# A change to a kernel

A Trainium2 kernel in Tile. Each change is traced through the code before it is run; then its result is given, and at the end why.

## The inputs

From the reference program:

~~~python
D_MODEL = 2048
BATCH = 1
SEQ = 256
DEPTH = 1
GLA_HEADS = 4
GLA_KEY_DIM = D_MODEL // 2
GLA_VAL_DIM = D_MODEL
GLA_HEAD_K = GLA_KEY_DIM // GLA_HEADS
GLA_HEAD_V = GLA_VAL_DIM // GLA_HEADS
GK_RANK = 16
GATE_LOGIT_NORMALIZER = 16.0
GLA_CHUNK = 64
DIFF_HEAD_DIM = 64
DIFF_HEADS = D_MODEL // (2 * DIFF_HEAD_DIM)
DIFF_QK_DIM = DIFF_HEADS * 2 * DIFF_HEAD_DIM
DIFF_VAL_DIM = DIFF_HEADS * 2 * DIFF_HEAD_DIM
Q_BLOCK = 128
SPLIT_SIZES = (
    GLA_KEY_DIM,
    GLA_KEY_DIM,
    GLA_VAL_DIM,
    GLA_VAL_DIM,
    GK_RANK,
    DIFF_QK_DIM,
    DIFF_QK_DIM,
    DIFF_VAL_DIM,
    DIFF_VAL_DIM,
    D_MODEL,
    D_MODEL,
)
N_IN = 4 * GLA_KEY_DIM // 2 + 2 * GLA_VAL_DIM + GK_RANK + 2 * DIFF_QK_DIM + 2 * DIFF_VAL_DIM + 2 * D_MODEL
EPS = 1e-6
kernel_name = "gla_diffattn_gated_hybrid"
_drawn_inputs = setup_inputs
def setup_inputs(seed: int = 0) -> dict:
    key = jax.random.key(seed)
    ks = jax.random.split(key, 13)
    f32 = jnp.float32
    x = jax.random.normal(ks[0], (BATCH, SEQ, D_MODEL), f32)
    pre_norm_g = 1.0 + 0.02 * jax.random.normal(ks[1], (DEPTH, D_MODEL), f32)
    post_norm_g = 1.0 + 0.02 * jax.random.normal(ks[2], (DEPTH, D_MODEL), f32)
    w_in = jax.random.normal(ks[3], (DEPTH, D_MODEL, N_IN), f32) * D_MODEL ** -0.5
    gla_gk_w2 = jax.random.normal(ks[4], (DEPTH, GK_RANK, GLA_KEY_DIM), f32) * GK_RANK ** -0.5
    gla_gk_b = 0.1 * jax.random.normal(ks[5], (DEPTH, GLA_KEY_DIM), f32)
    gla_norm_g = 1.0 + 0.02 * jax.random.normal(ks[6], (DEPTH, GLA_HEAD_V), f32)
    diff_lambda = 0.1 * jax.random.normal(ks[7], (DEPTH, 4, DIFF_HEAD_DIM), f32)
    diff_norm_g = 1.0 + 0.02 * jax.random.normal(ks[8], (DEPTH, 2 * DIFF_HEAD_DIM), f32)
    w_branch_a = jax.random.normal(ks[9], (DEPTH, GLA_VAL_DIM, D_MODEL), f32) * GLA_VAL_DIM ** -0.5
    w_branch_b = jax.random.normal(ks[10], (DEPTH, DIFF_VAL_DIM, D_MODEL), f32) * DIFF_VAL_DIM ** -0.5
    w_out = jax.random.normal(ks[11], (DEPTH, D_MODEL, D_MODEL), f32) * D_MODEL ** -0.5
    return {"x": x, "pre_norm_g": pre_norm_g, "post_norm_g": post_norm_g, "w_in": w_in,
            "gla_gk_w2": gla_gk_w2, "gla_gk_b": gla_gk_b, "gla_norm_g": gla_norm_g,
            "diff_lambda": diff_lambda, "diff_norm_g": diff_norm_g,
            "w_branch_a": w_branch_a, "w_branch_b": w_branch_b, "w_out": w_out}
def setup_inputs(seed=0):
    import zlib
    import numpy as np
    out = dict(_drawn_inputs(seed))
    spreads = {}
    factors = {}
    for name, (base, spread) in spreads.items():
        noise = np.random.default_rng([zlib.crc32(name.encode()), seed]).standard_normal(out[name].shape)
        drawn = base * np.exp(spread * noise) if base else spread * noise
        out[name] = __import__('jax').numpy.asarray(drawn.astype(out[name].dtype))
    for name, factor in factors.items():
        out[name] = (out[name] * factor).astype(out[name].dtype)
    return out
~~~

## The kernel

This version passes the check below. Parts that the changes do not touch are left out, as marked.

~~~python
from contextlib import ExitStack
import concourse.bass as bass
from concourse import mybir
from concourse._compat import with_exitstack
F32 = mybir.dt.float32
F32R = mybir.dt.float32r
BF16 = mybir.dt.bfloat16
U8 = mybir.dt.uint8
AF = mybir.ActivationFunctionType
ALU = mybir.AluOpType
AX = mybir.AxisListType
P = 128
D = 2048
S = 256
KT = D // P
EPS = 1e-6
LAM_INIT = 0.2
LEVELS = (1, 2, 4, 8, 16, 32, 64)
VG = (416, 416, 416, 416, 400)
RANK = 16
AHEAD = 3
LONG_FROM = 12
LANES = 3
X_LOADS = {0: (2, 2), 1: (4, 4), 2: (8, 4), 3: (12, 4)}
ROWS = {"two": 2, "tok": 4, "chan": KT}
WARM = 10
PRODUCTS = (1, 3, 2, 5, 6, 7, 4)
SETS = 10
MERGE = (0, 1, 6, 7)
GLA_GATES = (8, 9)
LEAD = 11
LINKS = {(3, 1): ("a", 0), (2, 0): ("a", 1), (7, 1): ("b", 0), (4, 0): ("b", 1)}
RAWS_AT = ((4, 1, 0), (2, 0, 1), (5, 1, 0))
PAIRS = [(g, pair) for g in range(4) for pair in range(2)]
EARLY = 3
PARTNERED = ((2, 1), (5, 1), (6, 0), (6, 1), (7, 0), (7, 1))
MORE_PARTNERS = ((0, 1, 0), (0, 1, 1), (0, 3, 1), (0, 5, 0))
SPILL_AT = (3, 0, 0)
PACE = {"linear": 1.5, "pairs": 1.75}
BIG = 16
SPARE = 2
MORE = 16
BRIDGE = 512
PUT_OFF = 6
LATE = (1, 5, 3, 6, 2, 7, 4)
LATE_COLS = ((0, 512), (1536, 1024))
LATE_ORDER = ".....p.p..pp.p.pp.p.p.pp.p.pp" ".pp.pp.p.pp.p.p.pp.p.pp"
BRANCH_COLS = (512, 0)
BRANCH_ORDER = ".p.p.p.p.pp.pp.pp.p.p.p..p"
HALF_SETS = ("ys0", "os0", "os1")
PARTS = ((0, 768, 0), (1024, 1664, 1), (1664, 2048, 0), (768, 1024, 1))
ENDS = ((0, 256, 0), (256, 768, 0), (1536, 2048, 0), (768, 1024, 0))
TURNED = (1024, 1536)
def chunk_plan():
    plan = [("v0", "two", "w_in", [(6144, RANK), (2048, 2 * VG[0] - RANK)])]
    at = 2 * VG[0] - RANK
# ... lines 57 to 84 left out
def tiles_of(n, kind):
    if kind == "set":
        return [(8 * i + 4 * t, 4, 512 * j, 512) for i in range(2) for j in range(2) for t in range(2)]
    if kind == "half":
        return [(4 * i, 4, 512 * j, 512) for i in range(2) for j in range(2)]
    if kind == "late":
        return [(r, 4, 0, n) for r in (8, 12)]
    return [(r, ROWS[kind], 0, n) for r in range(0, KT, ROWS[kind])]
def phase_steps():
    keys = ["v4"] + [f"{name}{hf}{c}" for hf in range(2) for name in ("k", "q") for c in range(4)]
    keys += [f"{name}{g}{c}" for g, pair in PAIRS[:EARLY] for name in ("dq", "dk") for c in (2 * pair, 2 * pair + 1)]
    other = [(key, r, h) for key in keys for r in range(4 if key == "v4" else 1) for h in range(2)]
    slots = [(s, prod, t) for s in range(SETS) for prod in PRODUCTS for t in range(2)]
    mixed = []
    for slot in slots:
        mixed += [("set", *slot, h) for h in range(2)]
        s, prod, t = slot
        for _ in range(((prod, t) in PARTNERED) + (slot in MORE_PARTNERS)):
            mixed.append(other.pop(0))
    return mixed + other
def half_set_steps(name):
    steps = []
    for prod in LATE:
        r = {1: 0, 2: 2}.get(prod)
        steps += [("part", name, prod, h) if r is None else (name, r, h) for h in range(2)]
    return steps
def branch_steps():
    plain = [("y03", r, h) for r in (2, 3) for h in range(2)]
    plain += [(f"y1{g}", r, h) for g in range(2) for r in range(2) for h in range(2)]
    parts = half_set_steps("ys0")
    return [(plain, parts)[n == "p"].pop(0) for n in BRANCH_ORDER]
def late_steps():
    plain = [(f"y1{g}", r, h) for g in (2, 3) for r in range(4) for h in range(2)]
    plain += [(f"o{g}", r, h) for r in range(2) for g in range(2) for h in range(2)]
    parts = half_set_steps("os0") + half_set_steps("os1")
    return [(plain, parts)[n == "p"].pop(0) for n in LATE_ORDER]
@with_exitstack
def hybrid_kernel(ctx: ExitStack, tc, xt, xn, preg, postg, w, w2, gkb, glag, lamv, diffg, ident_d, causal_d, lmask_d, out):
    nc = tc.nc
    pe, act, dve, pool, sp = nc.tensor, nc.scalar, nc.vector, nc.gpsimd, nc.sync
    const = ctx.enter_context(tc.tile_pool(name="const", bufs=1))
    wpool = ctx.enter_context(tc.tile_pool(name="wpool", bufs=3))
    big = ctx.enter_context(tc.tile_pool(name="big", bufs=BIG))
    spare = ctx.enter_context(tc.tile_pool(name="spare", bufs=SPARE))
    dram = ctx.enter_context(tc.tile_pool(name="dram", bufs=1, space=bass.MemoryType.DRAM))
    psum = ctx.enter_context(tc.tile_pool(name="psum", bufs=4, space=bass.MemoryType.PSUM))
    joint = ExitStack()
    blocks = joint.enter_context(tc.tile_pool(name="blocks", bufs=2))
    pools = [joint.enter_context(tc.tile_pool(name="first", bufs=2))]
    count = [0]
    def u(shape, name, dtype=F32):
        count[0] += 1
        return big.tile(shape, dtype, tag="u", name=f"{name}_{count[0]}")
    def u3(shape, name, dtype=F32):
        count[0] += 1
        return spare.tile(shape, dtype, tag="u3", name=f"{name}_{count[0]}")
    def u2(shape, name, dtype=F32):
        count[0] += 1
        return pools[1].tile(shape, dtype, tag="u2", name=f"{name}_{count[0]}")
    def sm(shape, name, dtype=F32, bufs=2):
        count[0] += 1
        return pools[0].tile(shape, dtype, tag=name, name=f"{name}_{count[0]}", bufs=bufs)
    def t2(shape, name):
        count[0] += 1
        return pools[0].tile(shape, F32, tag="t2", name=f"{name}_{count[0]}", bufs=4 if len(pools) == 1 else 12)
    def spill(t, name):
        count[0] += 1
        d = dram.tile(list(t.shape), t.dtype, name=f"{name}_{count[0]}")
        tc.keep_in_program_order(pool.dma_start(d, t))
        return d
    def fetch(d, name, make, queue=pool):
        t = make(list(d.shape), name, d.dtype)
        tc.keep_in_program_order(queue.dma_start(t, d))
        return t
    def ps(tag):
        count[0] += 1
        return psum.tile([P, 512], F32, tag=tag, name=f"{tag}_{count[0]}")
    def f32(ap):
        return ap.bitcast(F32)
    at = {}
    off = 0
    for key, kind, _, cols in chunk_plan():
        at[key] = []
        for _, rows, _, n in tiles_of(sum(c for _, c in cols), kind):
            at[key].append((off, rows * n))
            off += P * rows * n
    def halves_of(*keys):
        return [(key, r, h) for key in keys for r in range(len(at[key])) for h in range(2)]
    def heads_order(pairs):
        return halves_of(*(f"{name}{g}{c}" for g, pair in pairs for name in ("dq", "dk") for c in (2 * pair, 2 * pair + 1)))
# ... lines 175 to 181 left out
    def weights(key, r):
        a, size = at[key][r]
        return w[a : a + P * size].rearrange("(p n) -> p n", p=P), size
    def block(s, i, t):
        return weights(f"set{s}", 2 * i + t)[0]
    def link(s, name, t):
        count[0] += 1
        c = blocks.tile([P, 2048], F32, tag="chain", name=f"{name}_{count[0]}", bufs=6)
        i = (pool if s else sp).dma_start(c, block(s, {"a": 0, "b": 3}[name], t))
        if s:
            tc.keep_in_program_order(i)
        chain[s, name, t] = c
# ... lines 194 to 212 left out
        def accumulate(name, i):
            tc.keep_in_program_order(pool.dma_start(chain[s, name, i][:, c], block(s, 1, i)[:, c], accum_op=ALU.add))
# ... lines 215 to 225 left out
    def part_link(s, name, make=u2):
        first, second = {"b": (3, None), "f": (3, 1), "e": (1, 0)}[name]
        for h in range(2):
            c = slice(1024 * h, 1024 * h + 1024)
            t = chain[s, name, h] = make([P, 1024], f"part_{name}")
            tc.keep_in_program_order(sp.dma_start(t, weights(s, first)[0][:, c]))
            if second is not None:
                tc.keep_in_program_order(pool.dma_start(t, weights(s, second)[0][:, c], accum_op=ALU.add))
# ... lines 234 to 244 left out
    def part_follow(e):
        if e[0] == "part" and e[2] == 5:
            s, h, other = e[1], e[3], chain[e[1], "b", e[3]]
        elif e[0] in HALF_SETS and e[1] == 2:
            s, h = e[0], e[2]
            other = raws[e[0], 2][:, 1024 * h : 1024 * h + 1024]
        else:
            return
        t = chain[s, "e", h]
        dve.tensor_tensor(out=t, in0=t, in1=other, op=ALU.add)
    def load(j):
        key, r, h = seq[j]
        src, size = weights(key, r)
# ... lines 258 to 264 left out
        raw = raws[key, r] = wpool.tile([P, 2048], F32, tag="raw", name=f"raw_{count[0]}")
# ... lines 266 to 272 left out
    def emit_plain(j, key, r, h):
        n = at[key][r][1] // 2
        if key == "v0":
            if j:
                prep_x(j)
            if 6 <= j < 14:
                square_x(j - 6)
        alive[0] -= h
        return raws[key, r][:, n * h : n * h + n]
# ... lines 282 to 287 left out
    def load_next(done):
        j = max(loaded[0], done)
        while j < len(seq) and not (len(seq[j]) == 3 and seq[j][2] == 0):
            j += 1
        if j < len(seq) and alive[0] < 3:
            load(j)
            loaded[0] = j + 1
    def emit_half():
# ... lines 296 to 313 left out
        elif any(j in r and (j - r.start) % 4 == 3 for r in (long_lead, long_lead_a)):
            hi_t, lo_t = u3([P, 1024], "hi", F32R), u3([P, 1024], "lo", F32R)
        else:
            hi_t = wpool.tile([P, 1024], F32R, tag="hi", name=f"hi_{j}")
            lo_t = wpool.tile([P, 1024], F32R, tag="lo", name=f"lo_{j}")
# ... lines 319 to 335 left out
    def take(key):
        j = used[0]
        used[0] += 1
        while emitted[0] < min(j + 1 + AHEAD + (j in long_lead or j in long_lead_a), len(seq)):
            emit_half()
        e, hi, lo = ready.pop(j)
        assert key in (e, e[0]), (e, key)
        return hi, lo
    xs = [u([P, 2, 2, S], "xs", F32R) for _ in range(8)]
    preg_s = const.tile([P, KT], F32, name="preg_s")
    xraw = [u([P, 4, S], "xraw") for _ in range(4)]
    def load_x(kt, n, queue=sp):
        tc.keep_in_program_order(queue.dma_start(xraw[kt // 4][:, kt % 4 : kt % 4 + n, :], xt[:, kt : kt + n, :]))
    tc.keep_in_program_order(act.dma_start(preg_s, preg))
    load_x(0, 2)
    act.preload_act_table_set("natural_log_exp_and_others")
    def x_ops(kt):
        return xs[kt // 2][:, kt % 2, 0, :], xs[kt // 2][:, kt % 2, 1, :]
    def prep_x(kt):
        i, j = kt // 4, kt % 4
        src = xraw[i][:, j, :]
        g = preg_s[:, kt : kt + 1]
        hi, lo = x_ops(kt)
        for i in (
            act.activation(hi, src, AF.Copy, scale=g),
            dve.scalar_tensor_tensor(out=lo, in0=src, scalar=g, in1=f32(hi), op0=ALU.mult, op1=ALU.subtract),
        ):
            if kt < 2:
                tc.keep_in_program_order(i)
    ssum = t2([P, 512], "ssum")
    def square_x(i):
        src = xraw[i // 2][:, 2 * (i % 2) : 2 * (i % 2) + 2, :].rearrange("p a t -> p (a t)")
        t = t2([P, 512], "xsq") if i else ssum
        tc.keep_in_program_order(act.activation(t, src, AF.Square))
        if i:
            dve.tensor_tensor(out=ssum, in0=ssum, in1=t, op=ALU.add)
    ident = const.tile([P, P], F32, name="ident")
    causal = const.tile([P, 3, P], F32, name="causal")
    lmask = const.tile([P, len(LEVELS) + 2, S], U8, name="lmask")
    gkb_s = const.tile([P, 8], F32, name="gkb_s")
    glag_s = const.tile([P, 4], F32, name="glag_s")
    diffg_s = const.tile([P, 1], F32, name="diffg_s")
    lam_s = sm([P, 4, 64], "lam_s", bufs=1)
    w2_tile = [blocks.tile([P, 8, P], F32, tag="s2h", name="w2_raw", bufs=1).rearrange("p a t -> p (a t)")]
# ... lines 380 to 384 left out
        for t, src in ((gkb_s, gkb), (glag_s, glag), (diffg_s, diffg), (causal, causal_d)):
# ... lines 386 to 395 left out
    ones = const.tile([P, P], F32, name="ones")
# ... lines 397 to 400 left out
    for _ in range(WARM):
        pe.matmul(warm[:, :BRIDGE], ones_b[:, :P], ones_b, start=True, stop=True)
    rstd = const.tile([P, 2], F32, name="rstd")
    half_rstd = const.tile([P, 2], F32, name="half_rstd")
    minus_half = const.tile([P, 2], F32, name="minus_half")
    minus_rstd = const.tile([P, 2], F32, name="minus_rstd")
    const.tile([P, 22], F32, name="margin")
    rstd_bc = const.tile([P, S], F32, name="rstd_bc")
    neg_lam = const.tile([P, 1], F32, name="neg_lam")
    neg_scale = const.tile([P, 2, 2], F32, name="neg_scale")
    score_scale = const.tile([P, 2], F32, name="score_scale")
    gla_eps = const.tile([P, 2], F32, name="gla_eps")
    neg_diffg = const.tile([P, 1], F32, name="neg_diffg")
    neg_half = const.tile([P, 8], F32, name="neg_half")
    pool.memset(neg_half, -0.5)
    def rsqrt(dst, src):
        pool.tensor_tensor(out=dst, in0=src, in1=neg_half[:, : src.free_size()], op=ALU.pow)
    def norm():
        bank = ps("bg")
# ... lines 420 to 433 left out
    def norm_row():
        bank = ps("bg")
        for b in range(2):
            diag = sm([P, P], "diag")
            dve.tensor_scalar(out=diag, in0=ident, scalar1=rstd[:, b : b + 1], scalar2=None, op0=ALU.mult)
            pe.matmul(bank[:, P * b : P * b + P], ones, diag, start=True, stop=True)
        dve.tensor_copy(rstd_bc, bank[:, :S])
    def lam():
        late = tc.keep_in_program_order
        prod = sm([P, 2, 64], "lamp", bufs=1)
        for i in range(2):
            late(dve.tensor_tensor(out=prod[:, i, :], in0=lam_s[:, 2 * i, :], in1=lam_s[:, 2 * i + 1, :], op=ALU.mult))
        dots = sm([P, 2], "lamd", bufs=1)
        dve.tensor_reduce(out=dots, in_=prod, op=ALU.add, axis=AX.X)
        late(act.activation(dots, dots, AF.Exp))
        dve.tensor_scalar(out=neg_lam, in0=dots[:, 1:2], scalar1=dots[:, 0:1], scalar2=-LAM_INIT, op0=ALU.subtract, op1=ALU.add)
        dve.tensor_scalar(out=diffg_s, in0=diffg_s, scalar1=1.0 - LAM_INIT, scalar2=None, op0=ALU.mult)
        dve.tensor_scalar(out=neg_diffg, in0=diffg_s, scalar1=-1.0, scalar2=None, op0=ALU.mult)
    def x_pair(kt):
        return xs[kt // 2][:, kt % 2].rearrange("p i t -> p (i t)")
    tasks = []
    ts, heads = {}, {}
    DONE = object()
# ... lines 457 to 459 left out
    def advance(some):
        with tc.issue_after(latest[0]):
            for task in some:
                r = next(task, DONE)
                (eager.add if r == "go" else eager.discard)(task)
                if r is DONE:
                    tasks.remove(task)
    def pump(n=1):
        advance(tasks[:n])
    def pump_eager():
        advance([task for task in tasks[:2] if task in eager])
# ... lines 471 to 473 left out
    def tick(part):
        if pinned[0] or not ts:
            return
        beat[0] += part
        pace = PACE["pairs" if "out" in done else "linear"]
        if beat[0] > pace - 0.01:
            beat[0] -= pace
            beats[0] += 1
            pump(LANES)
    def product(out, pairs, first, last, **kw):
        for n, (lhs, rhs) in enumerate(pairs):
            i = pe.matmul(out, lhs, rhs, start=first and n == 0, stop=last and n == len(pairs) - 1, **kw)
        return i.ins
    def first_joint():
        n = VG[0]
        banks = [[ps(tag), ps(tag)] for tag in ("mm", "bg")]
# ... lines 490 to 506 left out
    def mm(*args, **kw):
        i = pe.matmul(*args, **kw)
        return tc.keep_in_program_order(i) if pinned[0] else i
    def half_tile(banks, n, q, ops, hi, lo, begin=0):
        for w, parts in ((hi, (0, 1)), (lo, (0,))):
            for j in range(2):
                kt = 2 * q + j
                a = ops(kt)
                for b in range(2):
                    for part in parts:
                        first, last = kt == begin and w is hi and part == 0, kt == KT - 1 and w is lo
                        i = mm(banks[b][:, :n], a[part][:, P * b : P * b + P], w[:, n * j : n * j + n], start=first, stop=last)
            latest[0] = i.ins
            tick(2 / 3 if w is hi else 1 / 3)
    edge = [False]
    def token_major(key, n, ops, step=1, upto=KT // 2):
        banks = [ps("mm"), ps("mm")]
        for q in range(upto):
            edge[0] = q in (0, KT // 2 - 2, KT // 2 - 1)
            half_tile(banks, n, q, ops, *take(key))
            if not ts:
                pump(step)
        return banks
# ... lines 530 to 544 left out
    def channel_major(key):
        o = ps("mm")
        for h in range(2):
            half_channel(o, h, *take(key))
        return o[:, :S], o[:, S:]
    def gate(bank, b, dst):
        act.activation(dst, bank, AF.Silu, scale=rstd[:, b : b + 1])
    def split_out(bank, hi, lo, gain):
        act.activation(hi, bank, AF.Copy, scale=gain)
        dve.scalar_tensor_tensor(out=lo, in0=bank, scalar=gain, in1=f32(hi), op0=ALU.mult, op1=ALU.subtract)
    vh, vl = [None] * 4, [None] * 4
    vspill = [None] * 4
    lr = const.tile([P, 2, P], F32, name="lr")
    pool.memset(lr, 0.0)
    ones_r = const.tile([P, P], F32R, name="ones_r")
    def lend(tag, name, dtype=F32):
        count[0] += 1
        return blocks.tile([P, 8, P], dtype, tag=tag, name=f"{name}_{count[0]}", bufs=1).rearrange("p a t -> p (a t)")
# ... lines 563 to 572 left out
        bank = ps("bg")
# ... lines 574 to 609 left out
    def evacuate(start, banks, n, lo):
        c0 = start
        while lo < n:
# ... lines 613 to 621 left out
            if c + m == 512:
                vspill[h] = spill(vh[h], "vh"), spill(vl[h], "vl")
            lo += m
            c0 += m
    def first_groups(banks):
        for g in range(2):
            evacuate(VG[0] * g - RANK * g, banks[g], VG[0], RANK * (1 - g))
            if g == 0:
                for b in range(2):
                    for i in range(4):
                        act.activation(lr[:, b, 32 * i : 32 * i + RANK], banks[0][b][:, :RANK], AF.Copy, scale=rstd[:, b : b + 1])
    sums = {}
    put_off = []
    def sum_operands():
# ... lines 636 to 641 left out
        for n in range(2):
            count[0] += 1
            temps.append(blocks.tile([P, 2, 8, P], F32, tag="chain", name=f"temp_{count[0]}", bufs=6))
        r1, s2, s4 = (temps[n // 2][:, n % 2] for n in range(3))
        def part(i, j, q):
            return xraw[2 * j + q][:, :, P * i : P * i + P]
        def rows(t, q):
            return t[:, 4 * q : 4 * q + 4]
        def split(name, t):
            hi, lo = (blocks.tile([P, 8, P], F32R, tag=f"{name}{e}", name=f"{name}{e}", bufs=1) for e in "hl")
            act.activation(hi, t, AF.Copy)
            dve.tensor_tensor(out=lo, in0=t, in1=f32(hi), op=ALU.subtract)
            sums[name] = hi, lo
# ... lines 655 to 665 left out
        def last_sum():
            r3 = temps[1][:, 1]
            for q in range(2):
                dve.tensor_tensor(out=rows(r3, q), in0=part(0, 0, q), in1=part(1, 0, q), op=ALU.subtract)
            split("r3", r3)
        put_off.append(last_sum)
    def late():
        norm_row()
        yield
        lam()
        yield
    tasks.append(load_constants())
    first_groups(first_joint())
    tasks.append(late())
    tasks.append(forget_gate())
    tasks.append(sum_operands())
    start = 2 * VG[0] - RANK
    for g in (2, 3):
        evacuate(start, token_major(f"v{g}", VG[g], x_ops, 2), VG[g], 0)
        start += VG[g]
    while tasks:
        pump()
    gspill = [None] * (2 * SETS)
    def head_part(t, o, o2, scaled):
        act.activation(t, o2, AF.Copy)
        dve.tensor_tensor(out=t, in0=o, in1=t, op=ALU.add)
        if scaled:
            dve.tensor_tensor(out=t, in0=t, in1=rstd_bc, op=ALU.mult)
    def split_spill(t):
        hi = t2([P, 2, S], "dh")
        act.activation(hi.bitcast(F32R), t, AF.Copy)
        dve.tensor_tensor(out=t, in0=t, in1=hi, op=ALU.subtract)
        count[0] += 1
        d = dram.tile([P, 2, 2, S], F32, name=f"heads_{count[0]}")
        for i, part in enumerate((hi, t)):
            tc.keep_in_program_order(pool.dma_start(d[:, i], part))
        return d
    def others():
        banks = [ps("bg"), ps("bg")]
        for q in range(KT // 2):
            half_tile(banks, VG[4], q, x_ops, *take("v4"))
            if q == KT // 2 - 1:
                evacuate(start, banks, VG[4], 0)
            yield
        bc = rstd_bc.rearrange("p (b t) -> p b t", b=2)
        for hf in range(2):
            for name in ("k", "q"):
                part = u([P, 2, 4, P], name)
                for c in range(4):
                    o = ps("bg")
                    for h in range(2):
                        half_channel(o, h, *take(f"{name}{hf}{c}"))
                        if h:
                            o1, o2 = (t.rearrange("p (b t) -> p b t", b=2) for t in (o[:, :S], o[:, S:]))
                            t = part[:, :, c, :]
                            act.activation(t, o2, AF.Copy)
                            dve.tensor_tensor(out=t, in0=o1, in1=t, op=ALU.add)
                            if name == "k":
                                dve.tensor_tensor(out=t, in0=t, in1=bc, op=ALU.mult)
                            if c == 3:
                                ts[name, hf] = spill(part, name)
                        yield
        for g, pair in PAIRS[:EARLY]:
            for name in ("dq", "dk"):
                t = t2([P, 2, S], name)
                for c in range(2):
                    o = ps("bg")
                    for h in range(2):
                        half_channel(o, h, *take(f"{name}{g}{2 * pair + c}"))
                        if h:
                            head_part(t[:, c, :], o[:, :S], o[:, S:], name == "dk")
                            if c:
                                heads[g, pair, name] = split_spill(t)
                        yield
    def operand(prod, kt):
        if prod in (1, 2, 4):
            i, j = {1: (0, 0), 2: (0, 1), 4: (1, 1)}[prod]
            return [t[:, P * i : P * i + P] for t in x_ops(8 * j + kt)]
        return [t[:, kt, :] for t in sums[{3: "s4", 5: "r1", 6: "s2", 7: "r3"}[prod]]]
    owed = []
    def settle_owed():
        while owed:
            n, t, name = owed.pop(0)
            gspill[n] = spill(t, name)
    def block_products(s):
        x = ps("mm")
        bank = {1: x, 6: x, 7: x, 4: x}
        kept, halves = {}, {}
        seeded = s > 0
        def right_done(b):
            dst = halves["r"][:, b, :]
            if s in MERGE:
                act.activation(dst, dst, AF.Tanh, scale=minus_half[:, b : b + 1])
            else:
                act.activation(dst, dst, AF.Silu, scale=minus_rstd[:, b : b + 1])
        def left_done(b, src):
            if s in MERGE:
                act.activation(halves["l"][:, b, :], src, AF.Tanh, scale=half_rstd[:, b : b + 1])
            elif s in GLA_GATES:
                gate(src, b, halves["l"][:, b, :])
            else:
                act.activation(halves["l"][:, b, :], src, AF.Copy, scale=rstd[:, b : b + 1])
        for prod in PRODUCTS:
            if prod not in bank:
                bank[prod] = ps("mm")
            out = bank[prod]
            for t in range(2):
                for h in range(2):
# ... lines 774 to 776 left out
                    for w, parts in ((hi, (0, 1)), (lo, (0,))):
                        for j in range(2):
                            kt = 4 * t + 2 * h + j
                            a = operand(prod, kt)
                            for part in parts:
                                first = prod not in ((6, 7, 2, 4) if seeded else (6, 7, 4)) and kt == 0 and w is hi and part == 0
                                last = kt == 7 and w is lo
                                i = mm(out, a[part], w[:, 512 * j : 512 * j + 512], start=first, stop=last, skip_group_check=out is x or prod == 2)
                    latest[0] = i.ins
                    if t and h:
                        if prod == 1 and seeded:
                            bank[2] = ps("mm")
                            act.activation(bank[2], x, AF.Copy)
                        elif prod in (1, 5):
                            kept[prod] = t2([P, 512], f"p{prod}")
                            act.activation(kept[prod], out, AF.Copy)
# ... lines 793 to 795 left out
                        if prod == 6:
                            halves["r"] = u([P, 2, 512], "gr")
                            with tc.high_priority(offset=100):
                                dve.tensor_tensor(out=halves["r"][:, 0, :], in0=x, in1=kept[3], op=ALU.add)
                            right_done(0)
                        if prod == 2:
                            halves["l"] = u([P, 2, 512], "gl")
                            if not seeded:
                                dve.tensor_tensor(out=halves["l"][:, 0, :], in0=out, in1=kept[1], op=ALU.add)
                            left_done(0, out if seeded else halves["l"][:, 0, :])
                        if prod == 7:
                            with tc.high_priority(offset=100):
                                dve.tensor_tensor(out=halves["r"][:, 1, :], in0=x, in1=kept[5], op=ALU.add)
                            right_done(1)
# ... lines 810 to 820 left out
    for n, step in enumerate(phase_steps()):
# ... lines 822 to 832 left out
    more = ctx.enter_context(tc.tile_pool(name="more", bufs=MORE))
    pools[:] = ctx.enter_context(tc.tile_pool(name="small", bufs=2)), more
    att = [None, None]
    def view(t, off, *dims):
        base = t[:, 0:1] if len(t.shape) == 2 else t.rearrange("p a b c -> p (a b c)")[:, 0:1]
        return bass.AP(base.tensor, base.offset + off, [list(base.ap[0])] + [list(d) for d in dims])
    def gla_scores(hf):
# ... lines 840 to 850 left out
        def add_pairs(dst, src, n):
            dst = dst.rearrange("p (g t) -> p g t", t=n)
            src = src.rearrange(pairs, i=2, t=n)
            dve.tensor_tensor(out=dst, in0=src[:, :, 0, :], in1=src[:, :, 1, :], op=ALU.add)
# ... lines 855 to 864 left out
        for n, m in enumerate(LEVELS):
# ... lines 866 to 900 left out
            else:
                for h in range(2):
                    o = bank[:, :S].rearrange("p (b h t) -> p b h t", b=2, h=2)[:, :, h, :]
                    for i in range(2):
                        c = 2 * h + i
                        pe.matmul(o, xk[:, P * c : P * c + P], xq.rearrange("p (b c t) -> p b c t", b=2, c=4)[:, :, c, :], start=i == 0, stop=i == 1)
            dims = ((256 - m, 2), (2 * m, P // m), (1, m))
            dve.copy_predicated(view(aall, m, *dims), lmask[:, n, :].rearrange("p (b s m) -> p b s m", b=2, m=m), bank[:, :S].rearrange("p (b s m) -> p b s m", b=2, m=m))
            yield
        bank = ps("bg")
        for h in range(2):
            for i in range(2):
                c = 2 * h + i
                pe.matmul(bank[:, P * h : P * h + P], k[:, 0, c], q[:, 1, c], start=i == 0, stop=i == 1)
        act.activation(aall[:, 2].rearrange("p h t -> p (h t)"), bank[:, :S], AF.Copy)
        act.activation(ah, aall, AF.Copy)
# ... lines 917 to 921 left out
    def gla_out():
        back = {}
        def bring(n):
            back[n] = [fetch(d, "vback", u) for d in vspill[n]]
        def weigh(n):
# ... lines 927 to 932 left out
            trio = lambda i, b: ((ah[:, i, h, :], xh_[:, b, :]), (ah[:, i, h, :], xl_[:, b, :]), (al[:, i, h, :], xh_[:, b, :]))
            product(banks[0], trio(0, 0), True, True)
            product(banks[1], trio(2, 0), True, False)
            product(banks[1], trio(1, 1), False, True)
            ssq = sm([P, 2], "gssq")
            junk = sm([P, 512], "junk", BF16, bufs=1)
            for b in range(2):
                act.activation(junk, banks[b], AF.Square, accum_out=ssq[:, b : b + 1])
# ... lines 941 to 945 left out
        def turn_heads(hf, j):
            bank = ps("bg")
            for h in range(2):
                for b in range(2):
                    pe.transpose(bank[:, P * (2 * h + b) : P * (2 * h + b) + P], gates[2 * hf + h][:, b, P * j : P * j + P], ident)
            i = 2 * hf + j // 2
            hi = oah[i][:, j % 2].rearrange("p h t -> p (h t)")
            lo = oal[i][:, j % 2].rearrange("p h t -> p (h t)")
            split_out(bank, hi, lo, glag_s[:, j : j + 1])
        while "scores0" not in done:
            yield
        bring(0)
        bring(1)
        yield
        while "scores1" not in done:
            yield
        bring(2)
        while len(gates) < 4:
            yield
        for n in range(7):
            if n < 4:
                weigh(n)
            if n == 0:
                bring(3)
            if n == 3:
                done.add("weighed")
            if n > 2:
                for j in range(2):
                    turn_heads((n - 3) // 2, 2 * ((n - 3) % 2) + j)
            yield None if n in (1, 2) else "go"
        done.add("out")
    obh, obl, ob_f32, ob_sums, values = [], [], [], {}, {}
    def place(t, d, h, swap):
        half = d[64 * swap : 64 * swap + 64, int(swap != h)] if swap is not None else d[:64, 0]
        step = 64 * 4 * S if swap is None else 64 * 4 * S + (2 * S, -2 * S)[h]
        src = bass.AP(half.tensor, half.offset, [list(half.ap[0]), [step, 2], [1, 2 * S]])
        tc.keep_in_program_order(sp.dma_start(f32(t[64 * h : 64 * h + 64]), src))
    scoring = {}
    waiting = [(g, pair) for g in range(4) for pair in range(2)]
    def diff_lane(n):
        cm = causal.rearrange("p a t -> p (a t)")
        cuts = ((0, P), (P, 3 * P))
        while ("scores1", "weighed")[n] not in done:
            yield
        kh, kl = (u([P, 2, 2, S], name, F32R) for name in ("kh", "kl"))
        next_q2 = []
        qh = sm([P, 2, P], "qh", F32R)
        for m in range(2):
            pool.memset(f32(kl[64 - 64 * m : P - 64 * m, m]), 0.0)
        missing = []
        og = []
        ahead = []
        def ask():
            if waiting:
                ahead.append(waiting.pop(0))
                missing.extend(("q", "kh", "kl"))
        def arrive():
            if not missing or (*ahead[0], "dk") not in heads:
                return
            g, pair = ahead[0]
            part = missing.pop(0)
            if part == "q":
                next_q2.append(u([P, 2, 2, S], "q2", F32R))
            elif part == "kh":
                tc.keep_in_program_order(sp.dma_start(f32(qh), heads[g, pair, "dq"][:, 0, :, :P]))
            for h in range(2):
                if part == "q":
                    place(next_q2[0], heads[g, pair, "dq"], h, 0)
                elif part == "kh":
                    place(kh, heads[g, pair, "dk"], h, None)
                else:
                    c = slice(64 * h, 64 * h + 64)
                    tc.keep_in_program_order(sp.dma_start(f32(kl[c, h]), heads[g, pair, "dk"][c, 1]))
        def scores(w):
            i2, q2 = w["h"] % 2, w["q2"]
            prob = w["prob"] = [t2([P, 384], f"prob{m}") for m in range(2)]
            mx, z = sm([P, 4], "mx", bufs=4), sm([P, 4], "z", bufs=4)
            w["z"] = z
            banks = [ps("bg"), ps("bg")]
            pe.matmul(banks[0][:, :S].rearrange("p (m t) -> p m t", m=2), qh[:, i2, :], kl[:, :, i2, :P], start=True, stop=False)
            for m in range(2):
                pe.matmul(banks[0][:, P * m : P * m + P], q2[:, m, i2, :P], kh[:, m, i2, :P], start=False, stop=m == 1)
            for m in range(2):
                o = banks[1][:, S * m : S * m + S]
                pe.matmul(o, q2[:, m, i2, P:], kh[:, m, i2, :], start=True, stop=False)
                pe.matmul(o, q2[:, m, i2, P:], kl[:, m, i2, :], start=False, stop=True)
            for b in range(2):
                for m in range(2):
                    lo, up = cuts[b]
                    n = up - lo
                    dve.tensor_tensor_reduce(out=prob[m][:, lo:up], in0=banks[b][:, n * m : n * m + n], in1=cm[:, lo:up], scale=1.0, scalar=-3e38, op0=ALU.add, op1=ALU.max, accum_out=mx[:, 2 * m + b : 2 * m + b + 1])
            dve.tensor_tensor(out=mx, in0=mx, in1=neg_scale.rearrange("p m b -> p (m b)"), op=ALU.mult)
            for m in range(2):
                for b in range(2):
                    lo, up = cuts[b]
                    i = 2 * m + b
                    act.activation(prob[m][:, lo:up], prob[m][:, lo:up], AF.Exp, scale=score_scale[:, b : b + 1], bias=mx[:, i : i + 1], accum_out=z[:, i : i + 1])
        def combine(w):
            z, prob = w["z"], w["prob"]
            c = sm([P, 2], "c", bufs=2)
            dve.reciprocal(out=c, in_=z[:, 2:4])
            dve.scalar_tensor_tensor(out=c, in0=z[:, 0:2], scalar=neg_lam, in1=c, op0=ALU.mult, op1=ALU.mult)
            for b in range(2):
                lo, up = cuts[b]
                dve.scalar_tensor_tensor(out=prob[0][:, lo:up], in0=prob[1][:, lo:up], scalar=c[:, b : b + 1], in1=prob[0][:, lo:up], op0=ALU.mult, op1=ALU.add)
        def turned(w):
            bank = ps("bg")
            for i in range(3):
                pe.transpose(bank[:, P * i : P * i + P], w["prob"][0][:, P * i : P * i + P], ident)
            w["wt"] = w["prob"][1]
            act.activation(w["wt"], bank[:, :384], AF.Copy)
        def weighted(w):
# ... lines 1058 to 1061 left out
            bank = ps("bg")
            hv = slice(P * h, P * h + P)
            pe.matmul(bank[:, :P], wt[:, :P], vv[:, 0, hv], start=True, stop=True)
            pe.matmul(bank[:, P : 2 * P], wt[:, P : 2 * P], vv[:, 0, hv], start=True, stop=False)
            pe.matmul(bank[:, P : 2 * P], wt[:, 2 * P :], vv[:, 1, hv], start=False, stop=True)
            w["out"] = og[0][:, h % 2]
            dve.tensor_tensor(out=w["out"], in0=bank[:, : 2 * P].rearrange("p (b t) -> p b t", b=2), in1=uu[:, :, hv], op=ALU.mult)
            ssq = sm([P, 2], "dssq", bufs=2)
            junk = sm([P, P], "junkd", BF16, bufs=1)
            for b in range(2):
                act.activation(junk, bank[:, P * b : P * b + P], AF.Square, accum_out=ssq[:, b : b + 1])
            e = sm([P, 2], "de", bufs=4)
            dve.scalar_tensor_tensor(out=e, in0=z[:, 0:2], scalar=EPS, in1=z[:, 0:2], op0=ALU.mult, op1=ALU.mult)
            dve.scalar_tensor_tensor(out=e, in0=ssq, scalar=1.0 / 128.0, in1=e, op0=ALU.mult, op1=ALU.add)
            rsqrt(e, e)
            w["scale"] = e
        def scaled(w):
            for b in range(2):
                act.activation(w["out"][:, b, :], w["out"][:, b, :], AF.Copy, scale=w["scale"][:, b : b + 1])
        def clear():
            return not edge[0] and turned_at[0] < beats[0]
        def turned_out(g, pair, rows):
            turned_at[0] = beats[0]
            bank = ps("mm")
            for i in range(2):
                for b in range(2):
                    pe.transpose(bank[:, P * (2 * i + b) : P * (2 * i + b) + P], rows[:, i, b, :], ident)
            if len(obh) == g:
                make = u2 if g < 2 else u
# ... lines 1091 to 1094 left out
                if g == 1:
                    for name in ("r1", "s4", "s2", "r3"):
                        t = (u if name == "r3" else u2)([P, 2, 4, P], "ob_" + name, F32R)
                        ob_sums[name] = t[:, 0], t[:, 1]
            hi = obh[g][:, 2 * pair : 2 * pair + 2, :].rearrange("p h t -> p (h t)")
            lo = obl[g][:, 2 * pair : 2 * pair + 2, :].rearrange("p h t -> p (h t)")
            if g < 2:
                rows = slice(2 * pair, 2 * pair + 2)
                copy = ob_f32[0][:, rows, :]
            if g == 0:
# ... lines 1105 to 1122 left out
        while ahead:
# ... lines 1124 to 1129 left out
            while scoring.get(1 - n):
                yield
            g, pair = ahead.pop()
            scoring[n] = True
            q2 = next_q2.pop()
            one, two = (dict(g=g, h=2 * pair + i, q2=q2) for i in range(2))
            scores(one)
            if last:
                scaled(last[2])
            if g not in values:
                values[g] = [fetch(gspill[2 * g + 4 + i], name, u, sp) for i, name in enumerate(("dv", "ub"))]
            yield
            scores(two)
            combine(one)
            held = last and (*last[:2], og[0])
            if held and clear():
                turned_out(*held)
                held = None
            last = g, pair, two
            ask()
            spare_q = bool(ahead) and ahead[0][0] < 3
            if spare_q:
                arrive()
            yield
            scoring[n] = False
            for work in (((turned, one), (combine, two)), ((weighted, one), (turned, two)), ((weighted, two), (scaled, one))):
                if work[0] != (turned, one) or not spare_q:
                    arrive()
                for part, w in work:
# ... lines 1159 to 1162 left out
                yield
            assert not held
        scaled(last[2])
        yield
# ... lines 1167 to 1170 left out
    tasks.extend(diff_lane(n) for n in range(2))
    def half_sums(copies, to):
        one, two = copies
        a11, a21, a12, a22 = (t[:, :, P * i : P * i + P] for t in (one, two) for i in range(2))
        def split(name, t):
            hi, lo = (t2([P, 4, P], f"{name}{x}") for x in "hl")
            to[name] = hi.bitcast(F32R), lo.bitcast(F32R)
            act.activation(to[name][0], t, AF.Copy)
            dve.tensor_tensor(out=to[name][1], in0=t, in1=hi, op=ALU.subtract)
        dve.tensor_tensor(out=a22, in0=a22, in1=a21, op=ALU.subtract)
        dve.tensor_tensor(out=a21, in0=a11, in1=a21, op=ALU.subtract)
        split("r1", a22)
        yield
        dve.scalar_tensor_tensor(out=a11, in0=a22, scalar=-1.0, in1=a11, op0=ALU.mult, op1=ALU.subtract)
        dve.scalar_tensor_tensor(out=a12, in0=a11, scalar=-1.0, in1=a12, op0=ALU.mult, op1=ALU.subtract)
        split("s4", a12)
        yield
        split("s2", a11)
        yield
        split("r3", a21)
    for n in range(4):
        gates.append(fetch(gspill[2 * GLA_GATES[0] + n], "ua", u2))
    def diff_heads(g, pair):
        for name in ("dq", "dk"):
            t = t2([P, 2, S], name)
            for c in range(2):
                head_part(t[:, c, :], *channel_major(f"{name}{g}{2 * pair + c}"), name == "dk")
            heads[g, pair, name] = split_spill(t)
    def a_ops(kt):
        h, j = kt // 4, kt % 4
        i = 2 * (h // 2) + j // 2
        return oah[i][:, j % 2, h % 2, :], oal[i][:, j % 2, h % 2, :]
    def b_ops(kt):
        return obh[kt // 4][:, kt % 4, :], obl[kt // 4][:, kt % 4, :]
    m0 = gspill[12:16]
    for g, pair in PAIRS[EARLY:]:
        diff_heads(g, pair)
    while "out" not in done:
        pump(LANES)
    parts_a = []
    def first_merged(g, banks):
        for b in range(2):
            t = parts_a[g][:, b, :]
            with tc.high_priority(offset=100):
                dve.scalar_tensor_tensor(out=t, in0=t, scalar=1.0, in1=banks[b], op0=ALU.add, op1=ALU.mult)
    for g in range(4):
        parts_a.append(fetch(m0[g], "part", u))
        banks = token_major(f"y0{g}", 512, a_ops, LANES, 4 if g == 3 else 8)
# ... lines 1219 to 1221 left out
    def settle(q):
        while not {("pair", q // 2, pair) for pair in range(2)} <= done:
            pump(LANES)
    mh = [u([P, 4, S], "mh", F32R) for _ in range(4)]
    ml = [u([P, 4, S], "ml", F32R) for _ in range(4)]
    turned_f32 = []
    def turn(g):
        for _ in range({0: 3}.get(g, 2)):
# ... lines 1230 to 1233 left out
        for i in range(2):
            bank = ps("bg")
            for j in range(2):
                for b in range(2):
                    c = P * (2 * i + j)
                    pe.transpose(bank[:, P * (2 * j + b) : P * (2 * j + b) + P], gb[g][:, b, c : c + P], ident)
            hi = mh[g][:, 2 * i : 2 * i + 2, :].rearrange("p a t -> p (a t)")
            lo = ml[g][:, 2 * i : 2 * i + 2, :].rearrange("p a t -> p (a t)")
# ... lines 1242 to 1247 left out
    def merged(g, banks):
        for b in range(2):
            t, src = gb[g][:, b, :], banks[b]
            if g < 2:
                src = ycell(b, g)
                dve.tensor_tensor(out=src, in0=banks[b], in1=src, op=ALU.add if 512 * g == BRANCH_COLS[0] else ALU.subtract)
            dve.scalar_tensor_tensor(out=t, in0=t, scalar=1.0, in1=src, op0=ALU.add, op1=ALU.mult)
            dve.tensor_tensor(out=t, in0=t, in1=parts_a[g][:, b, :], op=ALU.add)
        tasks.append(turn(g))
    yc = []
    def ycell(b, g):
        return yc[b][:, 512 * g : 512 * g + 512]
    pg, xres, yg = [], [], {}
    def m_ops(kt):
        return mh[kt // 4][:, kt % 4, :], ml[kt // 4][:, kt % 4, :]
    def cell(b, g):
        if (b, g // 2) not in yg:
            yg[b, g // 2] = u([P, 1024], "yg")
        return yg[b, g // 2][:, 512 * (g % 2) : 512 * (g % 2) + 512]
    ssq = sm([P, 2, 5], "ossq", bufs=1)
    def left(g):
        return any(512 * g == cols[0] for cols in LATE_COLS)
    def square(b, bank, n, i):
        junk = sm([P, 512], "junk", BF16, bufs=1)
        act.activation(junk[:, :n], bank, AF.Square, accum_out=ssq[:, b, i : i + 1])
    def total(b, g, bank, i=None):
        t = cell(b, g)
        tc.keep_in_program_order(dve.tensor_tensor(out=t, in0=bank, in1=t, op=ALU.add if left(g) else ALU.subtract))
        if i is not None:
            square(b, t, 512, i)
            gain(b, t, 512 * g, 512)
        return t
    def gain(b, src, lo, n):
        c = slice(lo % 1024, lo % 1024 + n)
        return dve.tensor_tensor(out=yg[b, lo // 1024][:, c], in0=src, in1=pg[lo // 1024][:, c], op=ALU.mult)
    def subtotal(b, parts):
        r = sm([P, 1], "or", bufs=2)
        dve.tensor_reduce(out=r, in_=ssq[:, b, :parts], op=ALU.add, axis=AX.X)
        dve.tensor_scalar(out=r, in0=r, scalar1=1.0 / D, scalar2=EPS, op0=ALU.mult, op1=ALU.add)
        return r
    def root(b, bank, n, r):
        junk = sm([P, 512], "junk", BF16, bufs=1)
        last = sm([P, 1], "olast", bufs=2)
        act.activation(junk[:, :n], bank, AF.Square, accum_out=last)
        tc.keep_in_program_order(dve.scalar_tensor_tensor(out=r, in0=last, scalar=1.0 / D, in1=r, op0=ALU.mult, op1=ALU.add))
        rsqrt(r, r)
    def send(b, r, parts):
        for lo, up, queue in parts:
            c = slice(lo % 1024, lo % 1024 + up - lo)
            t, x = yg[b, lo // 1024][:, c], xres[b][lo // 1024][:, c]
            tc.keep_in_program_order(dve.scalar_tensor_tensor(out=t, in0=t, scalar=r, in1=x, op0=ALU.mult, op1=ALU.add))
            (sp, act)[queue].dma_start(out[P * b : P * b + P, lo:up], t)
    def half_operand(ops, to, prod, kt):
        if prod in (1, 2, 4):
            i, j = {1: (0, 0), 2: (0, 1), 4: (1, 1)}[prod]
            return [t[:, P * i : P * i + P] for t in ops(4 * j + kt)]
        name = {3: "s4", 5: "r1", 6: "s2", 7: "r3"}[prod]
        while name not in to:
            pump(LANES)
        return [t[:, kt, :] for t in to[name]]
    held = {}
    def half_set(s, ops, to, place, cols):
        x, y, z = ps("bg"), None, None
        left_g, right_g = (c // 512 for c in cols)
# ... lines 1312 to 1395 left out
    for n, step in enumerate(branch_steps()):
        next(parts if step[0] in ("part", "ys0") else plain)
# ... lines 1398 to 1405 left out
    def late_sums():
        while not {("turn", 0), ("turn", 1)} <= done:
            yield
        yield from half_sums(turned_f32, late)
# ... lines 1410 to 1413 left out
    for step in late_steps():
        if step[0] in ("part", *HALF_SETS):
# ... lines 1416 to 1426 left out
        bank = ps("mm")
# ... lines 1428 to 1446 left out
    bank = ps("mm")
# ... lines 1448 to 1454 left out
        bank = held["x"][:, 256:] if c else ps("mm")[:, :256]
# ... lines 1456 to 1480 left out
def kernel(**inputs):
# ... lines 1482 to 1491 left out
    for _, kind, src, cols in chunk_plan():
# ... lines 1493 to 1526 left out
    args = [nc.dram_tensor(f"in_{n}_dram", v.shape, mybir.dt.from_np(v.dtype), kind="ExternalInput").ap() for n, v in arrays.items()]
    args.append(nc.dram_tensor("out_0_dram", (S, D), F32, kind="ExternalOutput").ap())
# ... lines 1529 to 1533 left out
~~~

## The check

Each version is built for the chip and then run in the instruction-level simulator with its race detector on. The run must end, and the outputs must be finite and agree with the reference within bounds. A version can fail by a data race, a semaphore race, a deadlock, NaN or inf, wrong values, a read of memory that it has not written, or a refusal by the build. The simulator fills memory that was never written with NaN and refuses most reads of bytes that still belong to an earlier tile. Tile gives a tile its slot at its first write; tiles of one tag take their slots in the order in which the code first writes them, while other ready work may be reordered; a deadlock over slots is found when the kernel is built.

## Change 1, to the kernel above

~~~diff
--- before.py
+++ after.py
@@ -691,14 +691,22 @@
         dve.tensor_tensor(out=t, in0=o, in1=t, op=ALU.add)
         if scaled:
             dve.tensor_tensor(out=t, in0=t, in1=rstd_bc, op=ALU.mult)
-    def split_spill(t):
+    def split_spill(t, name):
         hi = t2([P, 2, S], "dh")
         act.activation(hi.bitcast(F32R), t, AF.Copy)
         dve.tensor_tensor(out=t, in0=t, in1=hi, op=ALU.subtract)
         count[0] += 1
-        d = dram.tile([P, 2, 2, S], F32, name=f"heads_{count[0]}")
-        for i, part in enumerate((hi, t)):
-            tc.keep_in_program_order(pool.dma_start(d[:, i], part))
+        d = dram.tile([P if name == "dq" else 64, 2, 2 * S], F32, name=f"{name}_{count[0]}")
+        flat = "p a t -> p (a t)"
+        def store(to, part):
+            tc.keep_in_program_order(pool.dma_start(to, part.rearrange(flat)))
+        for m in range(2):
+            r = slice(64 * m, 64 * m + 64)
+            store(d[r if name == "dq" else slice(0, 64), m], hi[r])
+        if name == "dk":
+            return d, spill(t, "dl")
+        for m in range(2):
+            store(d[64 - 64 * m : P - 64 * m, m], t[64 * m : 64 * m + 64])
         return d
     def others():
         banks = [ps("bg"), ps("bg")]
@@ -735,7 +743,7 @@
                         if h:
                             head_part(t[:, c, :], o[:, :S], o[:, S:], name == "dk")
                             if c:
-                                heads[g, pair, name] = split_spill(t)
+                                heads[g, pair, name] = split_spill(t, name)
                         yield
     def operand(prod, kt):
         if prod in (1, 2, 4):
@@ -975,11 +983,8 @@
             yield None if n in (1, 2) else "go"
         done.add("out")
     obh, obl, ob_f32, ob_sums, values = [], [], [], {}, {}
-    def place(t, d, h, swap):
-        half = d[64 * swap : 64 * swap + 64, int(swap != h)] if swap is not None else d[:64, 0]
-        step = 64 * 4 * S if swap is None else 64 * 4 * S + (2 * S, -2 * S)[h]
-        src = bass.AP(half.tensor, half.offset, [list(half.ap[0]), [step, 2], [1, 2 * S]])
-        tc.keep_in_program_order(sp.dma_start(f32(t[64 * h : 64 * h + 64]), src))
+    def bring_part(t, d):
+        tc.keep_in_program_order(sp.dma_start(f32(t), d))
     scoring = {}
     waiting = [(g, pair) for g in range(4) for pair in range(2)]
     def diff_lane(n):
@@ -987,11 +992,8 @@
         cuts = ((0, P), (P, 3 * P))
         while ("scores1", "weighed")[n] not in done:
             yield
-        kh, kl = (u([P, 2, 2, S], name, F32R) for name in ("kh", "kl"))
+        kh, kl = u([P, 2, 2, S], "kh", F32R), u([P, 2, S], "kl", F32R)
         next_q2 = []
-        qh = sm([P, 2, P], "qh", F32R)
-        for m in range(2):
-            pool.memset(f32(kl[64 - 64 * m : P - 64 * m, m]), 0.0)
         missing = []
         og = []
         ahead = []
@@ -1004,31 +1006,27 @@
                 return
             g, pair = ahead[0]
             part = missing.pop(0)
+            flat = "p m i t -> p m (i t)"
             if part == "q":
                 next_q2.append(u([P, 2, 2, S], "q2", F32R))
+                bring_part(next_q2[0].rearrange(flat), heads[g, pair, "dq"])
             elif part == "kh":
-                tc.keep_in_program_order(sp.dma_start(f32(qh), heads[g, pair, "dq"][:, 0, :, :P]))
-            for h in range(2):
-                if part == "q":
-                    place(next_q2[0], heads[g, pair, "dq"], h, 0)
-                elif part == "kh":
-                    place(kh, heads[g, pair, "dk"], h, None)
-                else:
-                    c = slice(64 * h, 64 * h + 64)
-                    tc.keep_in_program_order(sp.dma_start(f32(kl[c, h]), heads[g, pair, "dk"][c, 1]))
+                for h in range(2):
+                    bring_part(kh[64 * h : 64 * h + 64].rearrange(flat), heads[g, pair, "dk"][0])
+            else:
+                bring_part(kl, heads[g, pair, "dk"][1])
         def scores(w):
             i2, q2 = w["h"] % 2, w["q2"]
             prob = w["prob"] = [t2([P, 384], f"prob{m}") for m in range(2)]
             mx, z = sm([P, 4], "mx", bufs=4), sm([P, 4], "z", bufs=4)
             w["z"] = z
             banks = [ps("bg"), ps("bg")]
-            pe.matmul(banks[0][:, :S].rearrange("p (m t) -> p m t", m=2), qh[:, i2, :], kl[:, :, i2, :P], start=True, stop=False)
-            for m in range(2):
-                pe.matmul(banks[0][:, P * m : P * m + P], q2[:, m, i2, :P], kh[:, m, i2, :P], start=False, stop=m == 1)
-            for m in range(2):
-                o = banks[1][:, S * m : S * m + S]
-                pe.matmul(o, q2[:, m, i2, P:], kh[:, m, i2, :], start=True, stop=False)
-                pe.matmul(o, q2[:, m, i2, P:], kl[:, m, i2, :], start=False, stop=True)
+            for b in range(2):
+                n = P * (b + 1)
+                for m in range(2):
+                    o, r = banks[b][:, n * m : n * m + n], slice(64 * m, 64 * m + 64)
+                    pe.matmul(o, q2[:, m, i2, P * b : P * b + P], kh[:, m, i2, :n], start=True, stop=False)
+                    pe.matmul(o, q2[r, m, i2, P * b : P * b + P], kl[r, i2, :n], start=False, stop=True)
             for b in range(2):
                 for m in range(2):
                     lo, up = cuts[b]
@@ -1195,7 +1193,7 @@
             t = t2([P, 2, S], name)
             for c in range(2):
                 head_part(t[:, c, :], *channel_major(f"{name}{g}{2 * pair + c}"), name == "dk")
-            heads[g, pair, name] = split_spill(t)
+            heads[g, pair, name] = split_spill(t, name)
     def a_ops(kt):
         h, j = kt // 4, kt % 4
         i = 2 * (h // 2) + j // 2
~~~

### Trace

1. Hunks in order.
- `split_spill(t, name)`: the DRAM tile becomes [128, 2, 512] for dq and [64, 2, 512] for dk. It is stored in 64-partition halves on the Pool queue. dk also returns `spill(t, "dl")`.
- `others`: passes `name`.
- `place` is replaced by `bring_part`, a plain SP DMA.
- `diff_lane`: `kl` shrinks to [P, 2, S] (tag `u`). `qh` and two Pool memsets are removed.
- `arrive`: new loads of `q2`, `kh` and `kl`.
- `scores`: new matmul order into two `bg` banks. The `kl` matmul takes 64 partitions starting at 64·m.
- `diff_heads`: passes `name`.

2. dq layout: is every byte of `d` written?
- The first loop writes hi[0:64] to d[0:64, 0] (m=0) and hi[64:128] to d[64:128, 1] (m=1).
- The second loop writes lo[0:64] to d[64:128, 0] (m=0) and lo[64:128] to d[0:64, 1] (m=1).
- The four quarters are disjoint and cover the tile. Each source is [64, 512], matching its destination.
- After `bring_part`, q2[:, 0] is hi of map 0 on rows 0–63 and lo of map 0 on rows 64–127. q2[:, 1] is lo of map 1 on rows 0–63 and hi of map 1 on rows 64–127.
- The old `place` with swap=0 gave, for h=0, hi[0:64] then lo[64:128], and for h=1, lo[0:64] then hi[64:128]. The layout is identical.

3. dk layout. d[0:64, m] receives hi[64m:64m+64], so both columns are written. Both halves of `kh` load the same `d`, so kh[:, m] is hi of map m repeated on both halves, as before. `spill(t, "dl")` holds lo as [128, 2, 256], which equals the new shape of `kl`. The load covers all 128 partitions, so the zero fill is no longer needed. `heads[..., "dk"]` is now a tuple, indexed `[0]` and `[1]`. `arrive` otherwise only tests the key.

4. Ordering of the stores and loads. The stores of `t` follow `dve.tensor_tensor(out=t, in0=t, in1=hi, ...)` and those of `hi` follow `act.activation(hi.bitcast(F32R), t, AF.Copy)`, through tile dependencies on `t` and `hi`. The loads read DRAM pool tiles written under the same name. The loads on SP go through `f32(t)`, so none casts on SP. The `keep_in_program_order` chain on Pool gains stores: 4 for dq and 3 for dk, against 2 each. They wait only on earlier work, so they add no cycle.

5. Removed blocks.
- The memsets were the first write of `kl`, straight after allocation. The first write is now the "kl" `arrive`.
- `kl` takes its `u` slot later than before, which shortens its hold on the slot. The order of first writes becomes q2, kh, kl.
- `qh` is referenced nowhere after the change.
- SBUF use shrinks: `qh` is gone, and the `u` slot size is the maximum over the tag, so it does not grow.
- The prologue calls of `arrive` (lines 1105–1129) are left out.
- The "kh" and "kl" reloads still come after `scores(two)`, so the write-after-read on those tiles is unchanged.

6. Arithmetic of `scores`.
- m=0: the full matmul gives (qh0 + ql0)·kh0 over K=128. The second matmul uses r=0:64, q2[0:64, 0] = qh0 and kl[0:64] = lo of map 0.
- m=1: r=64:128, q2[64:128, 1] = qh1 and kl[64:128] = lo of map 1.
- The old code's b=1 path multiplied the full q2 by a `kl` that was zero on the other half, which is the same three-term product. For b=0 it used `qh`, also the same.
- Columns for b=0 (n=128): 0:128 and 128:256. For b=1 (n=256): 0:256 and 256:512. The reader takes `banks[b][:, n * m : n * m + n]` with n = 128 and 256, so they match.
- Both operands start at partition 64·m, so the row position is consistent.

7. Written-bits. Per bank the sequence is start(m0), stop(m0), start(m1), stop(m1). The second `start=True` clears the bank's bits only after group m0 has finished, and it clears bits, not data. The groups are never open together, so the m0 result survives and accumulation is right.

8. TensorE neighbours: do different row tiles write one bank? The sequence into banks[0] is:
- A: K=128, columns 0:128.
- B: K=64, rows 0–63, columns 0:128.
- C: K=128, columns 128:256.
- D: K=64, rows 64–127, columns 128:256.

banks[1] repeats this with n=256. All outputs span 128 partitions, so all four quadrants are involved. B and D are two row tiles of the same 64-row tiling, and both write one bank × quadrant. Before the change every matmul here had K=128, so this pair is new.

9. What orders B and D?
- The Trainium skill, "PSUM — Partial Sum Buffer", states that different row tiles cannot access one PSUM bank at the same time and that software must synchronise them. It also states that two such writes from row tiles of one tiling mode raise the collision error.
- Tile gives two TensorE instructions queue order only. That order suffices except across row tiles of one tiling mode that write one bank × quadrant; giving each row tile its own PSUM tile keeps them apart.
- Here B and D share the tile `banks[b]`, and the printed lines add no manual dependency.

10. Does C, standing between them, close the suspicion?
- C uses all 128 rows, so it shares rows with both B and D. It may plausibly keep them apart on the array.
- The Trainium skill, "TensorE: Matmul & The Clock Gate", says matmuls start and end in program order, and that matmuls on distinct row groups run concurrently with starts a few nanoseconds apart.
- That order does not say B has completed before D starts. Whether a full-array matmul between two row tiles acts as a fence, the Trainium skill does not say.
- No semaphore lies between B and D: all three are TensorE instructions, which Tile gives queue order only.
- The pairs A–B and C–D also mix a full tile with a half tile on the same columns, under queue order alone.
- The suspicion stays open, and it applies on every call of `scores`.

11. Remaining places.
- D of banks[0] is followed by a full matmul into banks[1], a different live tile and so a different bank.
- The `tensor_tensor_reduce` reads wait on the matmuls through the bank tracking.
- A float32r matmul with K=64 at start partition 64 sits at a legal row position. Whether float32r restricts row tiling, the Trainium skill does not say, which leaves a small chance of a build refusal.
- No path to NaN or to unwritten reads was found in steps 2 and 3.

12. Weighing. Layouts, arithmetic, accumulation flags and slots all close. The open item is the pair of 64-row matmuls, `q2[r, m, ...]` against `kl[r, i2, :n]` for m=0 and m=1, writing the same PSUM bank with only queue order and one full matmul between them. It would be met at the first `scores` call. A build refusal would come earlier but has weaker support. A pass would need the intervening K=128 matmul to count as separation. The forecast is a PSUM bank conflict reported as a data race.

Verdict before the run: it fails with a data race (chance of passing: 42 in 100).

### Result

The version failed with a data race.

~~~text
PsumBankConflict: PSUM bank conflict (core 0): PE WRITE(bg_710_7064) and the earlier PE WRITE(bg_710_7064) both use PSUM bank 1, partitions 0-31, and nothing orders them: the earlier instruction is PE instruction #3762 and engine PE is only synchronized with PE instructions through #3728. PSUM collision: two Tensor Engine matmuls from different row tiles (stationary operands at SBUF partitions 0 and 64, tiling mode 64x128) write the same PSUM bank quadrant (partitions 0-127 and 0-127) without ordering. The PE array runs different row tiles of one tiling mode concurrently; on trn2 this is NRT error 1004 (PSUM_COLLISION) at 4 or more fp32 columns per matmul and silently wrong sums at 1-2 columns.
Prior Instruction I-7067 :  PE Matmult wait:S[DMAHW7_49]>=272 out=[dt.float32@bg_710_7064_set:[[512, 128], [1, 128]]] in=[dt.float32r@kl_671_6815_set:[[512, 64], [1, 128]], dt.float32r@q2_672_6816_set:[[1024, 64], [1, 128]]] start_tensor_calc=False stop_tensor_calc=True tile_size=(64, 128) tile_position=(0, 0) 
Current Instruction I-7069 :  PE Matmult out=[dt.float32@bg_710_7064_set+128:[[512, 128], [1, 128]]] in=[dt.float32r@kl_671_6815_set+32768:[[512, 64], [1, 128]], dt.float32r@q2_672_6816_set+66048:[[1024, 64], [1, 128]]] start_tensor_calc=False stop_tensor_calc=True tile_size=(64, 128) tile_position=(64, 0)  update:S[PE_49]+=4
~~~

## Trying a fix

Steps 8 and 9 found this fault: I-7067 is B, the kl/q2 matmul at tile_position (0, 0), and I-7069 is D at (64, 0), both writing bg_710_7064. A repair can keep the two row tiles in separate PSUM tiles; indexing the two banks by m does so.

~~~diff
--- before.py
+++ after.py
@@ -1025,5 +1025,5 @@
                 n = P * (b + 1)
                 for m in range(2):
-                    o, r = banks[b][:, n * m : n * m + n], slice(64 * m, 64 * m + 64)
+                    o, r = banks[m][:, cuts[b][0] : cuts[b][1]], slice(64 * m, 64 * m + 64)
                     pe.matmul(o, q2[:, m, i2, P * b : P * b + P], kh[:, m, i2, :n], start=True, stop=False)
                     pe.matmul(o, q2[r, m, i2, P * b : P * b + P], kl[r, i2, :n], start=False, stop=True)
@@ -1031,6 +1031,5 @@
                 for m in range(2):
                     lo, up = cuts[b]
-                    n = up - lo
-                    dve.tensor_tensor_reduce(out=prob[m][:, lo:up], in0=banks[b][:, n * m : n * m + n], in1=cm[:, lo:up], scale=1.0, scalar=-3e38, op0=ALU.add, op1=ALU.max, accum_out=mx[:, 2 * m + b : 2 * m + b + 1])
+                    dve.tensor_tensor_reduce(out=prob[m][:, lo:up], in0=banks[m][:, lo:up], in1=cm[:, lo:up], scale=1.0, scalar=-3e38, op0=ALU.add, op1=ALU.max, accum_out=mx[:, 2 * m + b : 2 * m + b + 1])
             dve.tensor_tensor(out=mx, in0=mx, in1=neg_scale.rearrange("p m b -> p (m b)"), op=ALU.mult)
             for m in range(2):
~~~

Each bank now meets one row tile: start 0 in banks[0], start 64 in banks[1]. Columns 0:128 and 128:384 fit in 512 and match the reader's cuts, and the groups still close one after another. The `bg` count stays at two, and a reused slot waits for its DVE reader. What remains is a fault after the first `scores` call that the stop hid, such as a late race on kh or kl; a pass is likely. Chance of passing: 84 in 100.

The patched version passed the check.

The patch cures the fault: each row tile now has its own PSUM tile, and the smaller `kl` and the dropped memsets stay. The run confirms this under the check; the patched version was not run on a chip. It gives up an overlap: the b=0 reduction of each m now shares its bank with the b=1 matmuls of the same m, so it can no longer run beside those. The two edits were only tested together.

## Why change 1 failed

The rule is that row tiles of one tiling mode may not write one PSUM bank × quadrant unsynchronised, even at disjoint columns. It comes from the Trainium skill, "PSUM — Partial Sum Buffer". The original kernel shared these banks safely because every score matmul spanned 128 partitions, those against `kl` by means of its zero padding.

On a chip such a collision is harmful. Whether the full matmul in between prevents the overlap there was not run.

The trace in hindsight. Steps 8 and 9 hold and decided it.

The results settle two doubts. Step 10's guess that C "may plausibly keep them apart" does not hold for the checker; for the chip it stays open. Step 11's float32r refusal did not occur, since the kernel built and ran to the 64-row matmuls.

Step 10's second suspicion, the pairs A–B and C–D mixing full and half tiles, is not what the message names. The patched version keeps such pairs in one bank and passes, so the checker accepts them under queue order. Step 5's order of first writes rested partly on the left-out first calls of `arrive`. Step 3's reason for dropping the zero fill is incomplete: the full load only means that every byte of `kl` is written, and it is the 64-row slices in `scores` that make the zeros unnecessary.

To carry over. When a change makes matmuls run on different row tiles of the array, for example by slicing operands to partitions 0–63 and 64–127 in place of zero padding, check whether two row tiles write the same PSUM bank and quadrant with nothing to synchronise them. Disjoint columns, queue order and a full matmul in between did not count as ordering here. Indexing the PSUM tiles by row tile keeps the two apart.
